# A change to a kernel

A Trainium2 kernel in raw Bass. Each change is traced through the code before it is run; then its result is given, and at the end why.

## The inputs

From the reference program:

~~~python
D_MODEL = 2048
BATCH = 1
SEQ = 512
DEPTH = 1
DEC_BATCH = 1
DEC_SEQ = 32
PAST_LEN = 512
CHUNK = 64
Q_BLOCK = 128
SB_HEAD_DIM = 128
SB_WIDTH = D_MODEL // 2
SB_HEADS = SB_WIDTH // SB_HEAD_DIM
RW_HEAD_DIM = 64
RW_WIDTH = D_MODEL // 2
RW_HEADS = RW_WIDTH // RW_HEAD_DIM
RW_DECAY_RANK = 64
RW_A_RANK = 64
RW_GATE_RANK = 128
RW_PROJ = 3 * RW_WIDTH + RW_DECAY_RANK + RW_A_RANK + RW_GATE_RANK
RW_SPLITS = [RW_WIDTH, 2 * RW_WIDTH, 3 * RW_WIDTH, 3 * RW_WIDTH + RW_DECAY_RANK,
             3 * RW_WIDTH + RW_DECAY_RANK + RW_A_RANK]
N_BRANCH = 2
IN_PROJ = 3 * SB_WIDTH + RW_PROJ + N_BRANCH * D_MODEL
IN_SPLITS = [SB_WIDTH, 2 * SB_WIDTH, 3 * SB_WIDTH, 3 * SB_WIDTH + RW_PROJ,
             3 * SB_WIDTH + RW_PROJ + D_MODEL]
PEER_HEADS = 8
PEER_NKEYS = 128
PEER_EXPERTS = PEER_NKEYS * PEER_NKEYS
PEER_QDIM = 256
PEER_HALF = PEER_QDIM // 2
PEER_TOPK = 16
PEER_TOKEN_BLOCK = 128
RMS_EPS = 1e-6
GN_EPS = 64e-5
~~~

The reference program's inputs, by name, type and shape:

~~~text
x_prompt: float32 [1, 512, 2048]
x_sample: float32 [1, 32, 2048]
cache_sb_k: float32 [1, 1, 512, 8, 128]
cache_sb_v: float32 [1, 1, 512, 8, 128]
state_rwkv_wkv: float32 [1, 1, 16, 64, 64]
state_rwkv_shift: float32 [1, 1, 1, 3328]
norm1_g: float32 [1, 2048]
w_in: float32 [1, 2048, 10496]
rw_mu: float32 [1, 3328]
rw_w0: float32 [1, 1024]
rw_w2: float32 [1, 64, 1024]
rw_a0: float32 [1, 1024]
rw_a2: float32 [1, 64, 1024]
rw_g2: float32 [1, 128, 1024]
rw_k_k: float32 [1, 1024]
rw_k_a: float32 [1, 1024]
rw_r_k: float32 [1, 16, 64]
rw_ln_g: float32 [1, 1024]
rw_ln_b: float32 [1, 1024]
w_branch_sb: float32 [1, 1024, 2048]
w_branch_rw: float32 [1, 1024, 2048]
w_out: float32 [1, 2048, 2048]
norm2_g: float32 [1, 2048]
peer_wq: float32 [1, 2048, 2048]
peer_k1: float32 [1, 128, 128]
peer_k2: float32 [1, 128, 128]
peer_u: float32 [1, 16384, 2048]
peer_v: float32 [1, 16384, 2048]
final_norm_g: float32 [2048]
~~~

## The kernel

This version passes the check below. Parts that the changes do not touch are left out, as marked.

~~~python
from contextlib import ExitStack
import numpy as np
import concourse.bass as bass
from concourse import mybir
F32 = mybir.dt.float32
F32R = mybir.dt.float32r
U32 = mybir.dt.uint32
I32 = mybir.dt.int32
ACT = mybir.ActivationFunctionType
ALU = mybir.AluOpType
AX_X = mybir.AxisListType.X
P = 128
D = 2048
KB = D // P
SEQ, DEC, PAST = 512, 32, 512
T = SEQ + DEC
H2 = T // 2
HEADS = 8
RW = 1024
PAIRS = RW // P
CH = 64
# ... lines 22 to 35 left out
C_N1, C_N2, C_NF = C_MUG + 1, C_MUG + 1 + KB, C_MUG + 1 + 2 * KB
# ... lines 37 to 63 left out
CST_AT = {}
_n = 0
for _k, _v in constants().items():
    CST_AT[_k] = (_n, _v.shape[1])
# ... lines 68 to 77 left out
    def __init__(self, eng, sem, steps, i, credit=0):
        self.credit = credit
        self.eng, self.sem, self.steps, self.i, self.k = eng, sem, steps, i, 0
    def __call__(self, instruction, wait=True):
# ... lines 82 to 89 left out
    def __init__(self, S, raw, hi, lo, base=0):
        self.S, self.raw, self.hi, self.lo, self.base = S, raw, hi, lo, base
        self.loaded = [S["w_loaded0"], S["w_loaded1"]]
        self.hi_done, self.split_done, self.used = S["w_hi"], S["w_split"], S["w_used"]
    def phase(self, base):
        return Stream(self.S, self.raw, self.hi, self.lo, base)
# ... lines 96 to 99 left out
    def load(self, sp, src, c, per=0, i=0):
        sp.wait_ge(self.split_done, 2 * per * i + 2 * (self.base + c) + 2)
        raw = self.raw[:, c % 2, :]
        if len(src.shape) == 3:
            raw = raw.rearrange("p (k n) -> p k n", k=src.shape[1])
        sp.dma_start(raw, src).then_inc(self.loaded[c % 2], 16)
    def split_hi(self, act, c, per=0, i=0):
        act.wait_ge(self.loaded[c % 2], per * 8 * i + 16 * ((self.base + c) // 2 + 1))
        act.wait_ge(self.used, 2 * per * i + 2 * (self.base + c) + 2)
        act.activation(self.hi[:, c % 2, :], self.raw[:, c % 2, :], ACT.Copy).then_inc(self.hi_done, 2)
    def split_lo(self, pool, c, per=0, i=0):
        pool.wait_ge(self.hi_done, 2 * per * i + 2 * (self.base + c) + 2)
        pool.tensor_tensor(self.lo[:, c % 2, :], self.raw[:, c % 2, :], self.hi[:, c % 2, :].bitcast(F32),
                           ALU.subtract).then_inc(self.split_done, 2)
# ... lines 114 to 124 left out
    def ready(self, pe, c, per=0, i=0, half=1):
        pe.wait_ge(self.split_done, 2 * per * i + 2 * (self.base + c) + 5 + half)
    def wait_used(self, eng, c, per=0, i=0, half=1):
# ... lines 128 to 130 left out
        self.A, self.u_d, self.ui, self.uo, self.halves, self.per = A, u_d, ui, uo, halves, per
        self.ni, self.no = ui_slots, uo_slots
        self.kn = KB // halves
        self.first, self.turned0, self.loaded0, self.stored0 = before or (0, 0, [0] * 4, [0] * 4)
# ... lines 135 to 139 left out
        self.after = (self.first + steps // halves, self.turned0 + self.ni + steps,
                      [self.loaded0[b] + 16 * (steps // self.ni) if b < self.ni else self.loaded0[b] for b in range(4)], self.stored_at)
# ... lines 142 to 145 left out
    def load(self, sp, c, i=0):
        sp.wait_ge(self.turned, self.per * i + (self.turned0 + c + 1))
        src = row(self.A["u"], (self.per // self.halves) * i + (self.first + c // self.halves))
        h = c % self.halves
        sp.dma_start(self.ui(c % self.ni), src[:, h * self.kn * P:(h + 1) * self.kn * P]).then_inc(self.loaded[c % self.ni], 16)
    def turn(self, dve, c, i=0):
        a, b = c % self.ni, c % self.no
        dve.wait_ge(self.loaded[a], 16 * (self.per // self.ni) * i + (self.loaded0[a] + 16 * (c // self.ni) + 16))
        dve.wait_ge(self.stored[b], 64 * (self.per // self.no) * i + (self.stored0[b] + 64 * (c // self.no) + 64))
        dve.transpose(self.uo(b).rearrange("p (e k j) -> p e k j", e=4, j=32),
                      self.ui(a).rearrange("p (k e j) -> p e k j", e=4, j=32)).then_inc(self.turned, 1)
    def store(self, sp, c, i=0):
        sp.wait_ge(self.turned, self.per * i + (self.turned0 + c + 1 + self.ni))
        block = row(self.u_d, (self.per // self.halves) * i + (self.first + c // self.halves))
        run, h = self.kn * 32, c % self.halves
# ... lines 161 to 167 left out
def product(pe, pieces, w_hi, w_lo, x_hi, x_lo, blocks, first=True, last=True):
# ... lines 169 to 178 left out
def build(nc, A, O):
    ctx = ExitStack()
    with ctx:
        S = Sems(nc, ctx)
        dram = lambda n, s: nc.dram_tensor(n, s, F32, kind="Internal").ap()
# ... lines 184 to 186 left out
        g_d = dram("g_d", (GB_N, P, NK, GB_T))
        pre_d = dram("pre_d", (PRE, P, TD))
        u_d = dram("u_d", (NK, P, D))
        accs = ctx.enter_context(nc.psum_tensor("accs", [P, 4, 512], F32))
        acc = [accs[:, 2 * b:2 * b + 2, :] for b in range(2)]
        psS = ctx.enter_context(nc.psum_tensor("psS", [P, 2, 512], F32))
        psR = ctx.enter_context(nc.psum_tensor("psR", [P, 2, 512], F32))
        sball = lambda n, s, d=F32: ctx.enter_context(nc.sbuf_tensor(n, s, d))
        par = sball("par", [P, NCOL])
        eps = sball("eps", [P, 2])
        W = Stream(S, sball("raw", [P, 2, D]), sball("whi", [P, 2, D], F32R), sball("wlo", [P, 2, D], F32R))
        counts = {"attention": 4 * HEADS, "rwkv": 6 * PAIRS + 2, "mix": KB, "out": KB, "n2": 2, "retrieval": 2 * PH + TAIL - 2, "gates": 2 * GB_N}
        base, at = {}, 0
# ... lines 200 to 202 left out
        with ExitStack() as front:
# ... lines 204 to 207 left out
                X = ctx1.enter_context(nc.sbuf_tensor("X", [P, KB, T], F32))
                norm(nc, S, "n1", A, par, eps, psS, X, C_N1, src=lambda a, b: A["xT"][:, a:b, :], hi=xh, lo=xl, W=W,
                     ahead=[A["w_in"][0], A["w_in"][8]], then=lambda pe: unit_product(pe, W, 0, acc[0], xh, xl))
            rows = attention(nc, S, A, O, W.phase(0), [A["w_in"][48], A["w_in"][49]], acc, psS, psR, xh, xl, gates_d, o_d, u_d)
            rows = rwkv(nc, S, A, O, W.phase(base["rwkv"]), [A["w_br"][0], A["w_br"][1]], acc, psS, psR, xh, xl, par, eps, gates_d, o_d, u_d, rows)
        with ExitStack() as back:
            sbk = lambda n, s, d=F32: back.enter_context(nc.sbuf_tensor(n, s, d))
            hh, hl = sbk("hh", [P, KB, T], F32R), sbk("hl", [P, KB, T], F32R)
            load_h = lambda a, b: h_d[a:b].rearrange("k p t -> p k t")
            rows = mix(nc, S, A, W.phase(base["mix"]), [A["w_out"][0], A["w_out"][1]], acc, psS, psR, hh, hl, gates_d, o_d, u_d, rows,
                       lambda pe: unit_product(pe, W.phase(base["out"]), 0, acc[0], hh, hl))
            with ExitStack() as ctx2:
                X = ctx2.enter_context(nc.sbuf_tensor("X2", [P, KB, T], F32))
                out_projection(nc, S, A, W.phase(base["out"]), [A["u"][0], A["u"][1]], acc, psS, hh, hl, X, u_d, rows)
                W2 = W.phase(base["n2"])
# ... lines 223 to 239 stand in the diff
        sem = lambda n: S[tag + n]
        block = ctx.enter_context(nc.Block())
        @block.sync
        def _(sp):
# ... lines 244 to 253 stand in the diff
                for c, unit in enumerate(following):
                    W.load(sp, unit, c + 2)
                sp.wait_ge(sem("kept"), 64)
            if out is not None:
                for k in range(KB):
                    sp.wait_ge(sem("scaled"), k + 2)
                    sp.dma_start(out[:, k, :], XT[:, k % 4, :]).then_inc(sem(f"stored{k % 4}"), 16)
                for b in range(4):
# ... lines 262 to 280 stand in the diff
                    act.activation(hi[:, k, :], XT[:, k % 4, :], ACT.Copy).then_inc(sem("hi"), 1)
            if following:
                W.split_hi(act, 2)
        @block.gpsimd
# ... lines 285 to 292 stand in the diff
        def _(pe):
# ... lines 294 to 300 stand in the diff
                                   start=k == 0, stop=k == KB - 1)
                mm.then_inc(sem("summed"), 1)
# ... lines 303 to 305 left out
                    pe.wait_ge(sem("lo"), k + 1)
# ... lines 307 to 313 left out
        def _(dve):
            if tag == "n1":
                dve.memset(eps[:, 0:1], RMS_EPS).then_inc(sem("set"), 1)
                dve.memset(eps[:, 1:2], GN_EPS).then_inc(sem("set"), 1)
# ... lines 318 to 324 stand in the diff
                if k < KB:
                    if k >= 4 and hi is not None:
                        dve.wait_ge(sem("lo"), k - 3)
                    if k >= 4 and out is not None:
                        dve.wait_ge(sem(f"stored{k % 4}"), 16 * (k // 4))
                    dve.scalar_tensor_tensor(XT[:, k % 4, :], X[:, k, :], par[:, gain + k:gain + k + 1], RS[:, :],
                                             ALU.mult, ALU.mult).then_inc(sem("scaled"), 1)
                if hi is not None and k >= 2:
                    dve.wait_ge(sem("scaled"), k)
# ... lines 334 to 339 stand in the diff
    W.ready(pe, c, per, i)
    s = c % 2
    return product(pe, [acc[:, h, 0:H2] for h in range(2)], lambda k: W.hi[:, s, k * P:(k + 1) * P], lambda k: W.lo[:, s, k * P:(k + 1) * P],
                   lambda k, h: xh[:, k, h * H2:(h + 1) * H2], lambda k, h: xl[:, k, h * H2:(h + 1) * H2], KB)
def dense_product(pe, W, c, out, xh, xl, per=0, i=0):
# ... lines 345 to 348 left out
def attention(nc, S, A, O, W, ahead, acc, psS, psR, xh, xl, gates_d, o_d, u_d):
    with ExitStack() as ctx:
        sb = lambda n, s, d=F32: ctx.enter_context(nc.sbuf_tensor(n, s, d))
        cst = {n: sb("at_" + n, [P, P]) for n in ("ident", "negtri", "negones", "before")}
# ... lines 353 to 357 left out
        UI, UO = sb("at_UI", [P, 2, D]), sb("at_UO", [P, 2, D])
        TURNS = AT_ROWS // HEADS
        R = Rows(S, A, u_d, lambda b: UI[:, b, :], lambda b: UO[:, b, :], None, 1, TURNS, HEADS, 2, 2)
# ... lines 361 to 371 left out
        UNITS = 4
# ... lines 373 to 385 left out
            def head(i, last):
                W.load(sp, row(A["w_in"], i + 16), 2, UNITS, i)
                sp.wait_ge(S["at_o_ready"], i + 1)
                sp.dma_start(CK[:, :], A["ckT"][bass.ds(i, 1)].rearrange("a p n -> (a p) n")).then_inc(S["cache_loaded"], 16)
                sp.dma_start(CV[:, :, :], A["cv"][bass.ds(i, 1)].rearrange("a p b n -> (a p) b n")).then_inc(S["cache_loaded"], 16)
                turned(i, last, (0, 1))
                W.load(sp, row(A["w_in"], i + 50), 3, UNITS, i)
                turned(i, last, (2, 3))
                for u in range(2):
                    W.load(sp, ahead[u] if last else row(A["w_in"], i + 1 + 8 * u), 4 + u, UNITS, i)
                    turned(i, last, (4 + 2 * u, 5 + 2 * u))
# ... lines 397 to 401 left out
        def _(pool):
            with pool.Fori(0, HEADS) as i:
                for u in range(UNITS):
                    W.split_lo(pool, u + 2, UNITS, i)
# ... lines 406 to 421 stand in the diff
                for kb in (3, 1):
                    mm = pe.matmul(z_at(kb), KT[:, kb * P:(kb + 1) * P], QT[:, kb * P:SEQ], start=kb == 3, stop=True,
# ... lines 424 to 447 left out
                tri(lambda b: z_at(2, b * P), (2, 3), cols)
                for b in range(5):
# ... lines 450 to 456 stand in the diff
                    pe.matmul(psR[:, 1, kb * P:SEQ], VTM[:, kb, :], WT[:, cols(kb)], start=kb == 0, stop=kb == 3,
                              skip_group_check=True)
                for b in range(4):
# ... lines 460 to 465 stand in the diff
            act.sem_inc(S["at_o_read"], 1)
            act.sem_inc(S["kv_stored"], 16)
            act.sem_inc(S["gate_stored"], 16)
            act.sem_inc(S["o_stored"], 16)
# ... lines 470 to 541 left out
def rwkv(nc, S, A, O, W, ahead, acc, psS, psR, xh, xl, par, eps, gates_d, o_d, u_d, before):
    with ExitStack() as ctx:
        sb = lambda n, s, d=F32: ctx.enter_context(nc.sbuf_tensor(n, s, d))
        EP = S0 + CH + 1
        ident, headones = sb("rw_ident", [P, P]), sb("rw_headones", [P, P])
        cm = sb("rw_chunk", [P, 10, CH])
        lr_mask, npair, npair_T, eye = cm[:, 0:2, :], cm[:, 2, :], cm[:, 3, :], cm[:, 4, :]
# ... lines 549 to 557 left out
        SG, K0 = shared("SG")
        AA, DI = shared("AA")
        CC, MV = shared("CC")
        GG, PP, BV = (sb(n, [P, E]) for n in ("GG", "PP", "BV"))
        AR = sb("AR", [P, 2, EP])
        YY = sb("YY", [P, E])
        TM, TS = sb("TM", [P, 4, 4, P]), sb("TS", [P, 4, CH])
        LTR, MTR = sb("LTR", [P, 9, 2, CH]), sb("MTR", [P, 9, 2, CH])
        TT = sb("TT", [P, 9, 2, CH])
        NT = sb("NT", [P, 9, P])
        ST = sb("ST", [P, 9, CH])
        UO = sb("rw_UO", [P, 2, D // 2])
# ... lines 570 to 572 left out
        UNITS, BASE, GATE0 = 6, 2, 8
        TURNS = 2 * RW_ROWS // PAIRS
        R = Rows(S, A, u_d, lambda b: (LTR.rearrange("p a b n -> p (a b n)"), MTR.rearrange("p a b n -> p (a b n)"),
# ... lines 576 to 582 stand in the diff
        pad = slice(S0, S0 + CH)
# ... lines 584 to 592 left out
        def token_major(j, q, a):
            return TS[rows(q), a, :] if j == 8 else TM[rows(q), j % 4, a, rows(j // 4)]
# ... lines 595 to 598 left out
        def _(sp):
# ... lines 600 to 628 left out
            R.finish(sp)
        @block.gpsimd
# ... lines 631 to 644 stand in the diff
                    if n == KB - 1:
                        mm.then_inc(W.used, 2)
                    yield
# ... lines 648 to 654 stand in the diff
                        yield from project(BASE + u, UNITS, i)
                background = gates()
# ... lines 657 to 703 left out
                def slot(n, *needs):
                    pe.wait_ge(S["rw_r_free"], NR * i + max([n + 1, *(m + 3 for m in needs)]))
# ... lines 706 to 709 left out
                def one(out, lhsT, rhs, start=True, stop=True, check=False):
                    return pe.matmul(out, lhsT, rhs, start=start, stop=stop, skip_group_check=not check)
# ... lines 712 to 762 left out
                for g, slots in enumerate((range(0, 4), range(4, 8), (8,))):
# ... lines 764 to 766 left out
                    for m, j, q in pairs(slots):
                        r = rows(q)
# ... lines 769 to 795 stand in the diff
                for q in range(2):
                    r = rows(q)
# ... lines 798 to 837 left out
            act.sem_inc(S["rw_s_free"], 1)
# ... lines 839 to 918 left out
        def _(dve):
# ... lines 920 to 939 left out
            with dve.Fori(0, PAIRS) as i:
# ... lines 941 to 960 left out
                dve.tensor_scalar(both(T1[:, :]), psS[:, :, 0:EH], 1e-24, None, ALU.max).then_inc(S["rw_s_free"], 1)
# ... lines 962 to 978 left out
                dve.tensor_tensor(both(BV[:, :]), psS[:, :, 0:EH], both(VM[:, 0:E]), ALU.mult).then_inc(S["rw_s_free"], 1)
                rs = Chain(dve, S["rw_steps"], NRS, i)
                counted = [0]
                def ready(n):
                    assert n == counted[0], (n, counted[0])
                    dve.wait_ge(S["rw_r_ready"], NR * i + n + 1)
                    return bank(n)
                def read(instruction):
                    counted[0] += 1
                    instruction.then_inc(S["rw_r_free"], 1)
                def after_read():
                    dve.wait_ge(S["rw_r_free"], NR * i + counted[0] + 2)
                def over(m, n):
                    return m.unsqueeze(1).to_broadcast([P, n, CH])
# ... lines 993 to 1026 left out
                for g, js in enumerate(y_slots):
                    ps, n = ready(p + g), len(js)
                    read(dve.tensor_copy(MV[:, js[0]:js[0] + n, :], slots(ps[:, 0:n * CH], n)))
                for g, (j, n) in enumerate(((0, 4), (4, 4), (8, 1))):
# ... lines 1031 to 1047 stand in the diff
                rs(dve.tensor_tensor(AR[:, 1, smp], AR[:, 1, smp], ps[:, 0:DEC], ALU.add), wait=False)
                rs(dve.tensor_copy(AR[:, 0, smp], ps[:, 64:64 + DEC]), wait=False)
                rs(dve.tensor_tensor(DI[:, 8, :], ps[:, 128:192], eye, ALU.add), wait=False)
# ... lines 1051 to 1079 left out
        sb = lambda n, s, d=F32: ctx.enter_context(nc.sbuf_tensor(n, s, d))
# ... lines 1081 to 1084 left out
        part = lambda n: lambda b: flat_of[:, n * (D // 2):(n + 1) * (D // 2)]
        R = Rows(S, A, u_d, part(0), part(1), before, 2, N, KB // N, 1, 1)
        ps = [(acc[0], acc[1]), (psS, psR)]
# ... lines 1088 to 1177 left out
def out_projection(nc, S, A, W, ahead, acc, psS, mh, ml, X, u_d, before):
    with ExitStack() as ctx:
        sb = lambda n, s, d=F32: ctx.enter_context(nc.sbuf_tensor(n, s, d))
# ... lines 1181 to 1183 left out
        R = Rows(S, A, u_d, lambda b: UI[:, b, :], lambda b: UO[:, b, :], before, 1, 3, KB // N, 3, 3)
# ... lines 1185 to 1242 left out
        def _(dve):
# ... lines 1244 to 1247 left out
            for q in range(4):
                dve.wait_ge(S[f"n1loaded{q}"], 32)
                with dve.Fori(2 * q, 2 * q + 2) as i:
                    for u in range(N):
                        W.wait_used(dve, u, N, i)
                        h = halves(flat(N * i + u))
# ... lines 1254 to 1263 stand in the diff
        IF = sb("IF", [P, 5, 2, TOPK])
        CA, CA2 = sb("CA", [P, 5, TOPK * TOPK]), sb("CA2", [P, 5, TOPK * TOPK])
# ... lines 1266 to 1276 left out
        rows = lambda t: P if t < 4 else DEC
# ... lines 1278 to 1287 left out
            def head(i, last):
                for u in range(2):
                    W.load(sp, row(A["u"], 2 * i + (u + 2)), u + 2, N, i)
                for u in range(2):
                    W.load(sp, row(A["u"], 2 * PH + 2 + u) if last else row(A["w_q"], 2 * i + u + 2), u + 4, N, i)
                    sp.wait_ge(S["tk_q"], N * i + u + 5)
                    sp.dma_start(row(pre_d, 2 * i + (u + 2)), GEL[:, u, :]).then_inc(S[f"tk_kept{u}"], 16)
# ... lines 1295 to 1397 left out
        def _(dve):
# ... lines 1399 to 1474 left out
            dve.tensor_copy(GT[:, :], picked(2)).then_inc(S["tk_gather"], 1)
            dve.wait_ge(S["tk_gather"], 1)
GB_T = 52
GB_N = TD // GB_T
# ... lines 1479 to 1502 stand in the diff
                    W.load(sp, ahead[u] if last else row(A["u"], N * i + c + 2 + TAIL), c + 2, N, i)
                for u in range(2):
# ... lines 1505 to 1511 stand in the diff
                token_block(i, 0, False)
# ... lines 1513 to 1521 stand in the diff
                for c in range(N):
# ... lines 1523 to 1541 stand in the diff
                        pe.wait_ge(S["gm_gelu"], N * i + c + 1)
# ... lines 1543 to 1546 left out
                background = units()
# ... lines 1548 to 1556 stand in the diff
                next(background, None)
        @block.scalar
        def _(act):
# ... lines 1560 to 1566 stand in the diff
                    c = 2 * par + u
                    W.wait_used(act, c, N, i)
                    act.wait_ge(S[f"gm_kept{u}"], 16 * (2 * i + par) + 16)
                    act.activation(GEL[:, u, :], acc[c % 2][:, 0, 0:TD], ACT.Gelu).then_inc(S["gm_gelu"], 1)
# ... lines 1571 to 1577 stand in the diff
                        unit_done(0)
# ... lines 1579 to 1582 left out
def experts(nc, S, A, W, accs, psS, psR, H, load_h, hh, hl, IDX, GT, g_d, pre_d, u_d):
    with ExitStack() as ctx:
        sb = lambda n, s, d=F32: ctx.enter_context(nc.sbuf_tensor(n, s, d))
# ... lines 1586 to 1588 left out
        R, Y = sb("R", [P, GBUF, D]), sb("Y", [P, D])
# ... lines 1590 to 1595 stand in the diff
        ITER = (GROUPS - FIRST) // 2 - 1
        C0 = START + 2 * FIRST
        UNITS = C0 + 2 + N * ITER + 6
# ... lines 1599 to 1604 left out
        for j in range(GROUPS - FIRST):
# ... lines 1606 to 1610 left out
            phases.append((order[:in_u], order[in_u:], len(gathers)))
# ... lines 1612 to 1617 stand in the diff
                W.load(sp, row(A["u"], k), c, N, i)
            def v_unit(c, i, group, half, per=N):
                src = v_units[group, half] if isinstance(group, int) else v_units[bass.ds(group, 1), half].rearrange("g p k n -> (g p) k n")
                W.load(sp, src, c, per, i)
            def gates(group, slot, count):
                sp.wait_ge(S["ex_coef"], count)
                src = g_d.rearrange("b p n t -> p b n t")
# ... lines 1625 to 1628 left out
                sp.dma_start(G[:, slot].rearrange("p b n t -> p b (n t)"), a.rearrange("p b n t -> p b (n t)")).then_inc(S[f"ex_gates{slot}"], 16)
            def kept(group):
                for k in range(2):
# ... lines 1632 to 1642 stand in the diff
            def first_groups(i, last=False):
# ... lines 1644 to 1679 left out
        def _(pool):
# ... lines 1681 to 1700 left out
            for j, (in_u, in_v, _) in enumerate(phases):
# ... lines 1702 to 1710 left out
                lo(c + 3, 0)
# ... lines 1712 to 1717 stand in the diff
                if count is not None:
                    pe.wait_ge(S["ex_coef"], count + 1)
                    if c % 2 == 0:
                        pe.wait_ge(S["ex_added"], 8 * count - 13)
# ... lines 1722 to 1775 left out
                v_products(c + 1, i, 1, 1, g + 1)
# ... lines 1777 to 1785 stand in the diff
                g, k = count // 2, count % 2
# ... lines 1787 to 1835 left out
            for g in range(FIRST, GROUPS - 1):
# ... lines 1837 to 1840 left out
                coef_hi(2 * g + 3)
# ... lines 1842 to 1852 stand in the diff
                if k == 0:
                    dve.wait_ge(S[f"ex_gates{par}"], 16 * (count // 4) + 16)
# ... lines 1855 to 1857 left out
            def coef_lo(count):
                par, k = count // 2 % 2, count % 2
                dve.wait_ge(S["ex_chi"], count + 1)
                dve.tensor_tensor(clo[:, par, k, :], u_bank(count), chi[:, par, k, :].bitcast(F32), ALU.subtract).then_inc(S["ex_coef"], 1)
            def add(half, c, group, per=N, at=0, to=8):
                for d in range(at, to):
                    if per != N and d % 4 == 0:
                        dve.wait_ge(S[f"ex_h{2 * half + d // 4}"], 16)
                    if d % 4 < 3:
                        dve.wait_ge(S["ex_v"], 12 * group + 6 * half + d - d // 4 + 1)
                    else:
                        W.wait_used(dve, c, half=d // 4)
                    h = H[:, 8 * half + d, 0:TD]
                    dve.tensor_tensor(h, v_bank(8 * half + d, per), h, ALU.add).then_inc(S["ex_added"], 1)
# ... lines 1872 to 1921 left out
            dve.wait_ge(S["ex_yt"], 1)
# ... lines 1923 to 1930 stand in the diff
    def blocks(w):
# ... lines 1932 to 1935 left out
    A = {}
# ... lines 1937 to 1960 left out
OUTS = {"kT": (HEADS, P, T), "vT": (HEADS, P, T), "wkvp": (PAIRS, P, CH), "wkvs": (PAIRS, P, CH), "shift": (P, 26, 2), "yT": (P, KB, T)}
# ... lines 1962 to 1966 left out
    A = {n: nc.dram_tensor("in_" + n, a.shape, F32, kind="ExternalInput").ap() for n, a in arrays.items()}
    O = {n: nc.dram_tensor("out_" + n, s, F32, kind="ExternalOutput").ap() for n, s in OUTS.items()}
# ... lines 1969 to 1977 left out
~~~

## The check

Each version is built for the chip and then run in the instruction-level simulator with its race detector on. The run must end, and the outputs must be finite and agree with the reference within bounds. A version can fail by a data race, a semaphore race, a deadlock, NaN or inf, wrong values, a read of memory that it has not written, or a refusal by the build. The simulator fills memory that was never written with NaN and refuses most reads of bytes that still belong to an earlier tile.

## Change 1, to the kernel above

~~~diff
--- before.py
+++ after.py
@@ -223,17 +223,18 @@
                 def two_units(pe):
                     for c in range(2):
                         yield from dense_product(pe, W2, c, acc[c][:, 0, 0:TD], hh, hl)
-                norm(nc, S, "n2", A, par, eps, psS, X, C_N2, hi=hh, lo=hl, keep=load_h, W=W2, then=two_units,
+                norm(nc, S, "n2", A, par, eps, psS, X, C_N2, hi=hh, lo=hl, keep=load_h, summed=True, W=W2, then=two_units,
                      following=[A["w_q"][0], A["w_q"][1]])
             IDX, GT = sbk("IDX", [P, P], U32), sbk("GT", [P, P])
             with ExitStack() as picks:
                 IT = picks.enter_context(nc.sbuf_tensor("IT", [P, 3, TD], F32))
-                retrieval(nc, S, A, W.phase(base["retrieval"]), [A["u"][TAIL], A["u"][TAIL + 1]], acc, psS, psR, hh, hl, IT, IDX, GT, pre_d)
-                gate_matrix(nc, S, A, W.phase(base["gates"]), [A["u"][PRE - 2], A["u"][PRE - 1]], acc, psS, psR, hh, hl, IT, g_d, pre_d)
+                iota = picks.enter_context(nc.sbuf_tensor("iota", [P, P], F32))
+                retrieval(nc, S, A, W.phase(base["retrieval"]), [A["u"][TAIL], A["u"][TAIL + 1]], acc, psS, psR, hh, hl, IT, iota, IDX, GT, pre_d)
+                gate_matrix(nc, S, A, W.phase(base["gates"]), [A["u"][PRE - 2], A["u"][PRE - 1]], acc, psS, psR, hh, hl, IT, iota, g_d, pre_d)
             H = sbk("H", [P, KB, T])
             experts(nc, S, A, W.phase(base["experts"]), accs, psS, psR, H, load_h, hh, hl, IDX, GT, g_d, pre_d, u_d)
-            norm(nc, S, "nf", A, par, eps, psS, H, C_NF, out=O["yT"])
-def norm(nc, S, tag, A, par, eps, ps, X, gain, src=None, hi=None, lo=None, out=None, W=None, ahead=(), keep=None, then=None, following=()):
+            norm(nc, S, "nf", A, par, eps, psS, H, C_NF, out=O["yT"], summed=True)
+def norm(nc, S, tag, A, par, eps, ps, X, gain, src=None, hi=None, lo=None, out=None, W=None, ahead=(), keep=None, then=None, following=(), summed=False):
     with ExitStack() as ctx:
         sb = lambda n, s, d=F32: ctx.enter_context(nc.sbuf_tensor(tag + n, s, d))
         SQ, RS, XT, ones = sb("SQ", [P, 2, T]), sb("RS", [P, T]), sb("XT", [P, 4, T]), sb("ones", [P, P])
@@ -244,10 +245,11 @@
             if src is not None:
                 for q in range(4):
                     sp.dma_start(X[:, 4 * q:4 * q + 4, :], src(4 * q, 4 * q + 4)).then_inc(sem(f"loaded{q}"), 16)
+                    if q == 2:
+                        W.load(sp, ahead[0], 0)
             if tag == "n1":
                 sp.dma_start(par[:, :], A["par"]).then_inc(sem("par"), 16)
-            for c, unit in enumerate(ahead):
-                W.load(sp, unit, c)
+                W.load(sp, ahead[1], 1)
             if keep is not None:
                 for q in range(4):
                     sp.dma_start(keep(4 * q, 4 * q + 4), X[:, 4 * q:4 * q + 4, :]).then_inc(sem("kept"), 16)
@@ -262,19 +264,21 @@
                     sp.wait_ge(sem(f"stored{b}"), 16 * KB // 4)
         @block.scalar
         def _(act):
-            for k in range(0 if keep is not None else KB):
+            for k in range(0 if summed else KB):
                 if src is not None and k % 4 == 0:
                     act.wait_ge(sem(f"loaded{k // 4}"), 16)
                 if k >= 2:
                     act.wait_ge(sem("summed"), k - 1)
                 act.activation(SQ[:, k % 2, :], X[:, k, :], ACT.Square).then_inc(sem("square"), 1)
-            if keep is None:
+                if ahead and k == 11:
+                    W.split_hi(act, 0)
+            if not summed:
                 act.wait_ge(sem("summed"), KB)
             act.wait_ge(sem("set"), 3 if tag == "n1" else 1)
             act.activation(RS[:, :].rearrange("p (h t) -> p h t", h=2), ps[:, :, 0:H2], ACT.Sqrt,
                            bias=eps[:, 0:1], scale=1.0 / D).then_inc(sem("square"), 1)
-            for c in range(len(ahead)):
-                W.split_hi(act, c)
+            if ahead:
+                W.split_hi(act, 1)
             if hi is not None:
                 for k in range(KB):
                     act.wait_ge(sem("scaled"), k + 2)
@@ -285,8 +289,7 @@
         def _(pool):
             if ahead:
                 W.start_pool(pool)
-                for c in range(len(ahead)):
-                    W.split_lo(pool, c)
+                W.split_lo(pool, 0)
             if following:
                 W.split_lo(pool, 2)
         @block.tensor
@@ -294,7 +297,7 @@
             if ahead:
                 W.start_pe(pe)
             pe.wait_ge(sem("set"), 3 if tag == "n1" else 1)
-            for k in range(0 if keep is not None else KB):
+            for k in range(0 if summed else KB):
                 pe.wait_ge(sem("square"), k + 1)
                 for half in range(2):
                     mm = pe.matmul(ps[:, half, 0:H2], ones[:, :], SQ[:, k % 2, half * H2:(half + 1) * H2],
@@ -318,7 +321,7 @@
             dve.memset(ones[:, :], 1.0).then_inc(sem("set"), 1)
             if tag == "n1":
                 dve.wait_ge(sem("par"), 16)
-            dve.wait_ge(sem("square"), 1 if keep is not None else KB + 1)
+            dve.wait_ge(sem("square"), 1 if summed else KB + 1)
             dve.reciprocal(RS[:, :], RS[:, :]).then_inc(sem("scaled"), 1)
             dve.wait_ge(sem("scaled"), 1)
             for k in range(KB + 2):
@@ -334,6 +337,8 @@
                     dve.wait_ge(sem("hi"), k - 1)
                     dve.tensor_tensor(lo[:, k - 2, :], XT[:, (k - 2) % 4, :], hi[:, k - 2, :].bitcast(F32),
                                       ALU.subtract).then_inc(sem("lo"), 1)
+            if ahead:
+                W.split_lo(dve, 1)
 def row(t, k):
     return t[k] if isinstance(k, int) else t[bass.ds(k, 1)].rearrange("a p n -> (a p) n")
 def unit_product(pe, W, c, acc, xh, xl, per=0, i=0):
@@ -406,16 +411,17 @@
         @block.tensor
         def _(pe):
             pe.sem_inc(S["at_o_ready"], 1)
-            pe.wait_ge(S["at_cst"], 64)
-            pe.wait_ge(S["pad_set"], 1)
-            with pe.Fori(0, HEADS) as i:
+            def head(i, first):
                 def project(u):
                     pe.wait_ge(S["at_acc_free"], UNITS * i + u + 1)
                     for mm in unit_product(pe, W, u, acc[u % 2], xh, xl, UNITS, i):
                         pass
                     mm.then_inc(W.used, 2)
-                for u in range(1, 3):
+                for u in range(1 if first else 0, 3):
                     project(u)
+                if first:
+                    pe.wait_ge(S["at_cst"], 64)
+                    pe.wait_ge(S["pad_set"], 1)
                 pe.wait_ge(S["at_acc_free"], UNITS * i + 4)
                 pe.wait_ge(S["cache_loaded"], 32 * i + 32)
                 pe.wait_ge(S["at_o_read"], i + 1)
@@ -450,7 +456,6 @@
                     mm = tri(lambda _: zbank["B"][:, 256 + 32 * b:288 + 32 * b], range(b, 5), smp)
                 mm.then_inc(S["tri_ready"], 1)
                 tri(lambda b: z_at(0, b * P), (0, 1, 2, 3), cols).then_inc(S["tri_ready"], 1)
-                project(UNITS)
                 pe.wait_ge(S["vtm_evac"], 2 * i + 2)
                 pe.wait_ge(S["wt_ready"], 4 * i + 4)
                 for kb in range(4):
@@ -460,6 +465,9 @@
                     pe.matmul(psS[:, 0, 0:DEC], CV[:, b, :], WT[:, smp(b)], start=b == 0, stop=False)
                 pe.matmul(psS[:, 0, 0:DEC], VTM[0:DEC, 4, :], WT[0:DEC, smp(4)], start=False,
                           stop=True).then_inc(S["at_o_ready"], 1)
+            head(0, True)
+            with pe.Fori(1, HEADS) as i:
+                head(i, False)
         @block.scalar
         def _(act):
             act.sem_inc(S["at_acc_free"], 2)
@@ -576,7 +584,7 @@
                                        TT.rearrange("p a b n -> p (a b n)"), NT.rearrange("p a n -> p (a n)"))[b][:, 0:D // 2],
                  lambda b: UO[:, b, :] if b < 2 else TM[:, 2 * b - 4:2 * b - 2].rearrange("p t a n -> p (t a n)"),
                  before, 2, TURNS, PAIRS, 4, 4)
-        NS, NPV, NGV, NRS, NR = 12, 24, 5, 18, 50
+        NS, NPV, NGV, NRS, NR = 12, 24, 5, 22, 50
         both = lambda t: t.rearrange("p (h t) -> p h t", h=2)
         rows = lambda hh: slice(CH * hh, CH * hh + CH)
         bank = lambda n: psR[:, n % 2, :]
@@ -631,14 +639,18 @@
         def _(pool):
             with pool.Fori(0, PAIRS) as i:
                 for u in range(UNITS):
+                    if u == 2:
+                        pool.wait_ge(S["rw_prep"], NPV * i + 5)
+                    if u == 3:
+                        pool.wait_ge(S["rw_prep"], NPV * i + 14)
+                    if u == 4:
+                        pool.wait_ge(S["rw_s_free"], NS * i + 6)
                     W.split_lo(pool, BASE + u, UNITS, i)
             for u in range(2):
                 W.split_lo(pool, BASE + UNITS * PAIRS + u)
         @block.tensor
         def _(pe):
             pe.sem_inc(S["rw_lora"], 1)
-            pe.wait_ge(S["rw_cst"], 64)
-            pe.wait_ge(S["rw_set"], 9)
             def project(c, per, i):
                 pe.wait_ge(S["rw_acc_free"], per * i + c + 1)
                 for n, mm in enumerate(unit_product(pe, W, c, acc[c % 2], xh, xl, per, i)):
@@ -648,7 +660,10 @@
             def run(steps):
                 for _ in steps:
                     pass
+            run(project(0, 0, 0))
             run(project(1, 0, 0))
+            pe.wait_ge(S["rw_cst"], 64)
+            pe.wait_ge(S["rw_set"], 9)
             with pe.Fori(0, PAIRS) as i:
                 def gates():
                     for u in range(3, 6):
@@ -769,27 +784,31 @@
                         one(o[r, m * P:m * P + CH], TT[r, j, 1, :], token_major(j, q, 0))
                         mm = one(o[r, m * P + CH:(m + 1) * P], TT[r, j, 1, :], MV[r, j, :])
                     filled(mm)
-                for q in range(2):
-                    slot(p + 5 + q, p + 3)
+                def places(n, x, t):
+                    for hh in range(2):
+                        q = x ^ hh
+                        yield bank(n)[rows(hh), t * CH:(t + 1) * CH], bank(n)[rows(hh), 256 + t * CH:256 + (t + 1) * CH], rows(q), 4 * hh + t, q
+                for x in range(2):
+                    slot(p + 5 + x, p + 3)
                     pass_waits()
-                    o, s = bank(p + 5 + q), rows(q)
-                    for hh in range(2):
-                        for t in range(4):
-                            j, r = 4 * hh + t, rows(hh)
-                            one(o[r, t * CH:(t + 1) * CH], NT[s, j, 0:CH], LTR[s, j, 1, :])
-                            one(o[r, 256 + t * CH:256 + (t + 1) * CH], NT[s, j, CH:P], LTR[s, j, 1, :], stop=False)
-                            mm = one(o[r, 256 + t * CH:256 + (t + 1) * CH], token_major(j, q, 3), MTR[s, j, 1, :], start=False)
+                    for t in range(4):
+                        for o, _, s, j, q in places(p + 5 + x, x, t):
+                            one(o, NT[s, j, 0:CH], LTR[s, j, 1, :])
+                        for _, o, s, j, q in places(p + 5 + x, x, t):
+                            one(o, NT[s, j, CH:P], LTR[s, j, 1, :], stop=False)
+                        for _, o, s, j, q in places(p + 5 + x, x, t):
+                            mm = one(o, token_major(j, q, 3), MTR[s, j, 1, :], start=False)
                     filled(mm)
-                for q in range(2):
-                    slot(p + 7 + q)
+                for x in range(2):
+                    slot(p + 7 + x)
                     pass_waits()
-                    o, s = bank(p + 7 + q), rows(q)
-                    for hh in range(2):
-                        for t in range(4):
-                            j, r = 4 * hh + t, rows(hh)
-                            one(o[r, t * CH:(t + 1) * CH], NT[s, j, 0:CH], token_major(j, q, 1))
-                            one(o[r, 256 + t * CH:256 + (t + 1) * CH], token_major(j, q, 2), token_major(j, q, 3), stop=False)
-                            mm = one(o[r, 256 + t * CH:256 + (t + 1) * CH], token_major(j, q, 1), NT[s, j, CH:P], start=False)
+                    for t in range(4):
+                        for o, _, s, j, q in places(p + 7 + x, x, t):
+                            one(o, NT[s, j, 0:CH], token_major(j, q, 1))
+                        for _, o, s, j, q in places(p + 7 + x, x, t):
+                            one(o, token_major(j, q, 2), token_major(j, q, 3), stop=False)
+                        for _, o, s, j, q in places(p + 7 + x, x, t):
+                            mm = one(o, token_major(j, q, 1), NT[s, j, CH:P], start=False)
                     filled(mm)
                 slot(p + 9, p + 4)
                 pass_waits()
@@ -1031,17 +1050,24 @@
                     ps = ready(p + 2 + g)
                     read(dve.tensor_scalar(NT[:, j:j + n, :], slots(ps[:, 0:n * P], n), -1.0, None, ALU.mult))
                 chunks = lambda t, q: t.rearrange("p (t q n) -> p t q n", q=2, n=CH)[:, :, q, :]
-                for q in range(2):
-                    ps = ready(p + 5 + q)
-                    o = chunks(AR[:, 1, 0:SEQ], q)
-                    rs(dve.tensor_tensor(o, o, slots(ps[:, 0:256], 4), ALU.add), wait=False)
-                    read(dve.tensor_copy(chunks(AR[:, 0, 0:SEQ], q), slots(ps[:, 256:512], 4)))
-                for q in range(2):
-                    ps = ready(p + 7 + q)
-                    rs(dve.tensor_tensor(DI[:, q:8:2, :], slots(ps[:, 0:256], 4), over(eye, 4), ALU.add), wait=False)
-                    end = PP[:, (q + 1) * CH - 1:SEQ:2 * CH]
-                    read(dve.tensor_tensor(K0[:, q:8:2, :], slots(ps[:, 256:512], 4),
-                                           end.unsqueeze(2).to_broadcast([P, 4, CH]), ALU.mult))
+                for x in range(2):
+                    ps = ready(p + 5 + x)
+                    for hh in range(2):
+                        r, q = rows(hh), x ^ hh
+                        o = chunks(AR[r, 1, 0:SEQ], q)
+                        rs(dve.tensor_tensor(o, o, slots(ps[r, 0:256], 4), ALU.add), wait=False)
+                        last = dve.tensor_copy(chunks(AR[r, 0, 0:SEQ], q), slots(ps[r, 256:512], 4))
+                    read(last)
+                for x in range(2):
+                    ps = ready(p + 7 + x)
+                    for hh in range(2):
+                        r, q = rows(hh), x ^ hh
+                        rs(dve.tensor_tensor(DI[r, q:8:2, :], slots(ps[r, 0:256], 4),
+                                             eye[r, :].unsqueeze(1).to_broadcast([CH, 4, CH]), ALU.add), wait=False)
+                        end = PP[r, (q + 1) * CH - 1:SEQ:2 * CH]
+                        last = dve.tensor_tensor(K0[r, q:8:2, :], slots(ps[r, 256:512], 4),
+                                                 end.unsqueeze(2).to_broadcast([CH, 4, CH]), ALU.mult)
+                    read(last)
                 ps = ready(p + 9)
                 send = PP[:, S0 + DEC - 1:S0 + DEC]
                 smp = slice(S0, S0 + DEC)
@@ -1254,10 +1280,10 @@
                         dve.tensor_tensor(h, acc[u][:, :, 0:H2], h, ALU.add).then_inc(S["wo_sum"], 1)
                         for c in range(1 + u):
                             R.turn(dve, u + c, i)
-def retrieval(nc, S, A, W, ahead, acc, psS, psR, hh, hl, IT, IDX, GT, pre_d):
+def retrieval(nc, S, A, W, ahead, acc, psS, psR, hh, hl, IT, iota, IDX, GT, pre_d):
     with ExitStack() as ctx:
         sb = lambda n, s, d=F32: ctx.enter_context(nc.sbuf_tensor(n, s, d))
-        ident, iota = sb("tk_ident", [P, P]), sb("tk_iota", [P, P])
+        ident = sb("tk_ident", [P, P])
         QT, KEYS = sb("tk_QT", [P, 2, T]), sb("KEYS", [P, 2, NK])
         SC, SC2 = sb("SC", [P, 1, 5, 2, NK]), sb("SC2", [P, 5, 2, NK])
         V, I = sb("V", [P, 5, 2, TOPK]), sb("I", [P, 5, 2, TOPK], U32)
@@ -1479,24 +1505,24 @@
 TAIL = 2 + 2 * PH + 8
 START = 2
 PRE = TAIL + 2 * GB_N + START
-def gate_matrix(nc, S, A, W, ahead, acc, psS, psR, hh, hl, IT, g_d, pre_d):
+def gate_matrix(nc, S, A, W, ahead, acc, psS, psR, hh, hl, IT, iota, g_d, pre_d):
     with ExitStack() as ctx:
         sb = lambda n, s, d=F32: ctx.enter_context(nc.sbuf_tensor(n, s, d))
-        iota = sb("gm_iota", [P, P])
-        ONE = sb("ONE", [P, 3, 4, 2, P])
+        ONE = sb("ONE", [P, 4, 4, 2, P])
         STG = sb("STG", [P, 2, NK, GB_T])
         GEL = sb("GEL", [P, 2, TD])
         QUADS, N = GB_T // 4, 4
         STEPS = [2, 2, 3, 2, 3, 2, 3, 2, 3, 2, 3, 2, 3]
         ITER = GB_N // 2
         MIDDLE = QUADS // 2
-        bank = lambda q: (psS, psR)[q % 4 // 2][:, q % 2, :]
-        def turn(q, n):
-            return q + 1 if q >= n else max(x for x in range(QUADS) if x % n == q) + 1 - QUADS + n
+        SLOT = [*range(4)] * 3 + [1]
+        bank = lambda q: (psS, psR)[SLOT[q] // 2][:, SLOT[q] % 2, :]
+        def turn(q):
+            users = [x for x in range(q - QUADS, q) if SLOT[x] == SLOT[q]]
+            return max(users) + 1 + QUADS
         block = ctx.enter_context(nc.Block())
         @block.sync
         def _(sp):
-            sp.dma_start(iota[:, :], A["cst"][:, CST_AT["iota"][0]:CST_AT["iota"][0] + P]).then_inc(S["gm_cst"], 16)
             def token_block(i, par, last):
                 for u in range(2):
                     c = 2 * par + u
@@ -1505,7 +1531,7 @@
                     c = 2 * par + u
                     sp.wait_ge(S["gm_gelu"], N * i + c + 3)
                     sp.dma_start(row(pre_d, N * i + c + TAIL), GEL[:, u, :]).then_inc(S[f"gm_kept{u}"], 16)
-                sp.wait_ge(S["gm_evac"], QUADS * (2 * i + par + 1) + 4)
+                sp.wait_ge(S["gm_evac"], QUADS * (2 * i + par + 2))
                 sp.dma_start(g_d[bass.ds(2 * i + par, 1)].rearrange("a p n t -> (a p) (n t)"),
                              STG[:, par].rearrange("p n t -> p (n t)")).then_inc(S[f"gm_stored{par}"], 16)
             with sp.Fori(0, ITER - 1) as i:
@@ -1513,9 +1539,6 @@
                 token_block(i, 1, False)
             token_block(ITER - 1, 0, False)
             token_block(ITER - 1, 1, True)
-            for n in range(2):
-                sp.wait_ge(S[f"gm_stored{n}"], 16 * ITER + 16)
-                sp.wait_ge(S[f"gm_kept{n}"], 16 * GB_N + 16)
         @block.gpsimd
         def _(pool):
             with pool.Fori(0, ITER) as i:
@@ -1523,19 +1546,18 @@
                     W.split_lo(pool, c + 2, N, i)
         @block.vector
         def _(dve):
-            dve.wait_ge(S["gm_cst"], 16)
             with dve.Fori(0, GB_N) as i:
                 for q in range(QUADS):
-                    dve.wait_ge(S["gm_summed"], QUADS * i + turn(q, 3))
+                    dve.wait_ge(S["gm_summed"], QUADS * i + turn(q))
                     for j in range(4):
                         tok = bass.ds(GB_T * i + 4 * q + j, 1)
-                        dve.tensor_scalar(ONE[:, q % 3, j, 0, :], iota[:, :], IT[:, 0, tok], IT[:, 2, tok], ALU.is_equal, ALU.mult)
+                        dve.tensor_scalar(ONE[:, SLOT[q], j, 0, :], iota[:, :], IT[:, 0, tok], IT[:, 2, tok], ALU.is_equal, ALU.mult)
                     four = IT[:, 1, bass.ds(GB_T * i + 4 * q, 4)].unsqueeze(2).to_broadcast([P, 4, P])
-                    dve.tensor_tensor(ONE[:, q % 3, :, 1, :], iota[:, :].unsqueeze(1).to_broadcast([P, 4, P]), four,
+                    dve.tensor_tensor(ONE[:, SLOT[q], :, 1, :], iota[:, :].unsqueeze(1).to_broadcast([P, 4, P]), four,
                                       ALU.is_equal).then_inc(S["gm_onehot"], 1)
         @block.tensor
         def _(pe):
-            pe.sem_inc(S["gm_summed"], 3)
+            pe.sem_inc(S["gm_summed"], QUADS)
             with pe.Fori(0, ITER) as i:
                 def units():
                     for c in range(N):
@@ -1548,9 +1570,9 @@
                 for par in range(2):
                     for q in range(QUADS):
                         pe.wait_ge(S["gm_onehot"], QUADS * (2 * i + par) + q + 1)
-                        pe.wait_ge(S["gm_evac"], QUADS * (2 * i + par) + turn(q, 4))
+                        pe.wait_ge(S["gm_evac"], QUADS * (2 * i + par) + turn(q))
                         for j in range(4):
-                            mm = pe.matmul(bank(q)[:, j * P:(j + 1) * P], ONE[:, q % 3, j, 1, :], ONE[:, q % 3, j, 0, :], start=True, stop=True)
+                            mm = pe.matmul(bank(q)[:, j * P:(j + 1) * P], ONE[:, SLOT[q], j, 1, :], ONE[:, SLOT[q], j, 0, :], start=True, stop=True)
                         mm.then_inc(S["gm_summed"], 1)
                         for _ in range(STEPS[q]):
                             next(background)
@@ -1560,7 +1582,7 @@
             for n in range(2):
                 act.sem_inc(S[f"gm_stored{n}"], 16)
                 act.sem_inc(S[f"gm_kept{n}"], 16)
-            act.sem_inc(S["gm_evac"], 4)
+            act.sem_inc(S["gm_evac"], QUADS)
             act.sem_inc(S["gm_gelu"], 2)
             def token_block(i, par):
                 def unit_done(u):
@@ -1571,7 +1593,7 @@
                     W.split_hi(act, c + 2, N, i)
                 act.wait_ge(S[f"gm_stored{par}"], 16 * i + 16)
                 for q in range(QUADS):
-                    act.wait_ge(S["gm_summed"], QUADS * (2 * i + par) + q + 4)
+                    act.wait_ge(S["gm_summed"], QUADS * (2 * i + par + 1) + q + 1)
                     act.activation(STG[:, par, :, 4 * q:4 * q + 4], bank(q).rearrange("p (t n) -> p n t", t=4),
                                    ACT.Copy).then_inc(S["gm_evac"], 1)
                     if q == MIDDLE:
@@ -1590,6 +1612,10 @@
         HD, identr = sb("HD", [P, P]), sb("identr", [P, P], F32R)
         GROUPS = NK // 2
         N = 8
+        even, odd = R[:, 0, 0:T], R[:, 0, D // 2:D // 2 + T]
+        squares = [R[:, 1, 0:T], R[:, 1, D // 2:D // 2 + T], R[:, 2, 512:512 + T], R[:, 2, 1280:1280 + T]]
+        square_at = lambda d: (even, odd)[d] if d < 2 else squares[(d - 2) % 4]
+        all_ones = R[:, 2, 0:P]
         v_units = v_rows(A)
         block = ctx.enter_context(nc.Block())
         FIRST = PRE // 2
@@ -1612,6 +1638,10 @@
             gathers += order
             dotted, summed = dotted + nu, summed + nv
         assert dotted == P and summed == P, (dotted, summed)
+        def gates_stored(eng):
+            for n in range(2):
+                eng.wait_ge(S[f"gm_stored{n}"], 16 * (GB_N // 2) + 16)
+                eng.wait_ge(S[f"gm_kept{n}"], 16 * GB_N + 16)
         @block.sync
         def _(sp):
             def u_unit(c, i, k):
@@ -1632,11 +1662,12 @@
                     sp.wait_ge(S["ex_gelu"], 2 * group + k + 1)
                     sp.dma_start(GE[:, k, :], row(pre_d, 2 * group + k)).then_inc(S[f"ex_kept{k}"], 16)
             a, w = CST_AT["ident"]
+            for h in range(2):
+                v_unit(2 + h, 0, 0, h)
+            gates_stored(sp)
             kept(0)
             gates(0, 0, 1)
             sp.dma_start(Y[:, 0:P], A["cst"][:, a:a + w]).then_inc(S["ex_cst"], 16)
-            for h in range(2):
-                v_unit(2 + h, 0, 0, h)
             for k in range(START):
                 sp.wait_ge(S["ex_early"], k + 1)
                 sp.dma_start(row(pre_d, PRE - START + k), early[:, k, :]).then_inc(S["ex_early_kept"], 16)
@@ -1712,6 +1743,11 @@
                 gather(len(in_v) - 1 if in_v else 0)
                 lo(c + 3, 1)
             assert issued[0] == len(gathers)
+            for d in range(2, KB, 2):
+                pool.wait_ge(S["ex_square"], d + 1)
+                if d > 2:
+                    pool.wait_ge(S["ex_even"], d // 2 - 1)
+                pool.tensor_tensor(even, even, square_at(d), ALU.add).then_inc(S["ex_even"], 1)
         @block.tensor
         def _(pe):
             def u_products(c, i, count=None):
@@ -1777,9 +1813,14 @@
             with pe.Fori(0, ITER) as i:
                 groups(i)
             groups(ITER, 1)
+            for part, (x, sem) in enumerate(((even, "ex_even"), (odd, "ex_odd"))):
+                pe.wait_ge(S[sem], KB // 2 - 1)
+                for half in range(2):
+                    pe.matmul(psS[:, half, 0:H2], all_ones, x[:, half * H2:(half + 1) * H2], start=part == 0, stop=part == 1)
         @block.scalar
         def _(act):
             act.sem_inc(S["ex_gelu"], 2)
+            gates_stored(act)
             act.wait_ge(S["ex_cst"], 16)
             act.activation(identr[:, :], Y[:, 0:P], ACT.Copy).then_inc(S["ex_ident"], 1)
             def kept(count):
@@ -1842,11 +1883,17 @@
                 unit_done(c + 2)
                 unit_done(c + 3)
                 gather_gelu(g + 1 - FIRST)
+            for d in range(KB):
+                act.wait_ge(S["ex_added"], 16 * (GROUPS - 1) + d + 5)
+                if d >= 6:
+                    act.wait_ge(S[("ex_even", "ex_odd")[d % 2]], (d - 4) // 2)
+                act.activation(square_at(d), H[:, d, :], ACT.Square).then_inc(S["ex_square"], 1)
         @block.vector
         def _(dve):
             dve.sem_inc(S["ex_coef"], 2)
             dve.sem_inc(S["ex_added"], 4)
             dve.sem_inc(S["gx_done"], GBUF)
+            gates_stored(dve)
             dve.wait_ge(S["ex_ident"], 1)
             def scale(count):
                 par, k = count // 2 % 2, count % 2
@@ -1923,8 +1970,17 @@
             for b in range(4):
                 h = H[:, 4 * b:4 * b + 4, TD:T]
                 dve.tensor_tensor(h, accs[:, b, :].rearrange("p (k t) -> p k t", k=4), h, ALU.add)
-            add(0, UNITS - 2, GROUPS - 1)
-            add(1, UNITS - 1, GROUPS - 1)
+            dve.memset(all_ones, 1.0)
+            def odd_squares(d):
+                dve.wait_ge(S["ex_square"], d + 1)
+                if d > 3:
+                    dve.wait_ge(S["ex_odd"], (d - 3) // 2)
+                dve.tensor_tensor(odd, odd, square_at(d), ALU.add).then_inc(S["ex_odd"], 1)
+            for d in range(KB):
+                add(d // 8, UNITS - 2 + d // 8, GROUPS - 1, at=d % 8, to=d % 8 + 1)
+                if d >= 5 and d % 2:
+                    odd_squares(d - 2)
+            odd_squares(KB - 1)
 def layout(x):
     c = np.ascontiguousarray
     f = lambda a: np.asarray(a)
~~~

### Trace

1. Hunks in order.
 - `norm` calls: flag `summed` replaces `keep` as the skip test, and `iota` moves to the shared `picks` scope.
 - `norm` body: unit 0 of W is loaded and hi-split earlier. Its lo split stays on Pool, and unit 1's lo split moves to Vector (`w_hi`, `w_split`).
 - `attention` PE: head 0 is peeled and `project(UNITS)` removed.
 - `rwkv`: NRS 18 to 22, three Pool waits, an extra `project(0, 0, 0)`, and `places` changing which quadrants pair in psR banks, with matching Vector reads.
 - `gate_matrix`: four ONE slots, SLOT, `turn`, offsets of 13, closing waits removed.
 - `experts`: `gates_stored`, v loads moved up, squares built in R, final sum into psS.

2. Load nesting. `W.load(sp, ahead[1], 1)` is indented under `if tag == "n1"`, so n2 and nf with an empty `ahead` never index it. Its wait is split_done >= 4; unit 0's is >= 2. `ready` for c=0 wants 6 and each split adds 2, so the start value is 4. Both loads proceed.

3. Flag `summed`. For nf, Scalar skips the squares, waits `set` >= 1 and issues Sqrt; Vector waits `square` >= 1. One increment meets one wait. psS must then hold the sums, checked in step 10.

4. The lo split of the first two units. Pool runs `W.split_lo(pool, 0)`, waiting w_hi >= 2 and adding 2 to w_split. Vector runs `W.split_lo(dve, 1)`, waiting w_hi >= 4 and adding 2 to the same w_split. Can Vector's increment come first? Vector's earlier waits are `scaled`, `hi`, `lo`, `par` and `square`. Scalar, which feeds them, waits on `loaded`, `summed`, `set`, `w_loaded` and `w_used`, and printed `split_hi` never waits on w_split. PE's square sums wait on `square` and `set`. Sync's load of unit 1 needs only 4. No printed path leads from Pool's completed subtraction of unit 0 to Vector's of unit 1.

5. Who waits between those values? `then=lambda pe: unit_product(pe, W, 0, ...)` calls `W.ready(pe, 0)`, that is w_split >= 6. From 4, Pool's +2 gives 6, and Vector's +2 alone also gives 6. PE then reads `W.lo[:, 0]`, which only Pool's increment covers. Before the change both increments came from Pool, unit 0 first. Timing favours Pool, since Vector comes after sixteen scaled tiles, but timing is not an order. This wait can be met by different increments.

6. Attention. `range(1 if first else 0, 3)` is (1, 2) for head 0, whose unit 0 norm already did, and (0, 1, 2) afterwards. Unit 4i+4 therefore runs at the start of head i+1, with the same at_acc_free threshold 4(i+1)+1. At i=7 the split of c=5 wants w_used >= 56+10+2 = 68 = 4+2*32, reached by units 0..31. Unit 32 becomes rwkv's `project(0, 0, 0)`. rw_acc_free already had to reach 2 for project(1), so 1 is met.

7. Rwkv placement. For x=0, hh=0 uses q=0 and hh=1 uses q=1; x=1 swaps them. Outputs use partitions 0..63 and 64..127, which are different quadrants, and the Trainium skill's PSUM page lets one bank serve different column tiles. Does a start wipe an open group? A start clears only its own quadrants, and within a half the order is low start, high start, high accumulate. Nothing intervenes. Vector reads with the same `x ^ hh` and matching start partitions. Four more `rs` calls give 22. The last read of each bank signals free.

8. Pool waits `rw_prep` 5 and 14 and `rw_s_free` 6 depend on omitted lines; their thresholds cannot be confirmed here.

9. Gate matrix. turn(0): slot 0 was last used at x=-5, giving 9; from a start of 13, block i-1's q=8 gives 13i+9. turn(1): x=-1 gives 13. turn(4)=14. turn(12): x=9 gives 23. All match. Scalar waits 13(b+1)+q+1, and sync waits 13(b+2) after all 13 evacuations. iota is loaded in retrieval under the same name and its scope outlives both blocks; the loading line is omitted.

10. Experts. gm_stored reaches 16+4*16 = 80 and gm_kept 16+8*16 = 144, equal to the waits. Pool has no such wait; its splits follow Scalar's hi split, which is behind `gates_stored(act)`, but whether a gather precedes them is omitted. Square d waits ex_added >= 16*63+d+5, which is 4+16*63+(d+1). Buffers: d=6 wants ex_even >= 1, which consumed d=2. d=15 wants ex_odd >= 5, which consumed d=11. Pool gives 7 even additions, Vector 7 odd ones (3 to 15). odd_squares(3) runs after add 5, so Scalar at d=7 is freed. `all_ones` is set before the first final add, and PE sees it through ex_added, ex_square and ex_even. Whether v_bank(15) is in psS is omitted.

11. Weighing. Slot counts, square buffers and the moved projection all close. The riskiest access that stays open is PE's read of `W.lo[:, 0]` in the first norm: w_split >= 6 can be satisfied by an unordered Vector increment as well as by Pool's. It occurs in the first block, ahead of anything else doubtful. The forecast is a semaphore race there.

Verdict before the run: it fails with a semaphore race (chance of passing: 38 in 100).

### Result

The version failed with a semaphore race.

~~~text
SemaphoreRace: DVE (I-394) increments semaphore 103:w_split from 6 to 8 and is not ordered after PE (I-196)'s wait for it >= 6, which can be met by Pool (I-142) (incremented it to 6) and also by this update: on hardware the wait may pass after either.
~~~

## Trying a fix

Steps 4 and 5 found it: PE (I-196) is the `W.ready(pe, 0)` wait for `w_split` >= 6, Pool (I-142) the counted increment, and DVE (I-394) the unordered 6-to-8 increment of `W.split_lo(dve, 1)`. Vector must first wait for Pool's 6.

~~~diff
--- before.py
+++ after.py
@@ -339,4 +339,5 @@
                                       ALU.subtract).then_inc(sem("lo"), 1)
             if ahead:
+                dve.wait_ge(W.split_done, 6)
                 W.split_lo(dve, 1)
 def row(t, k):
~~~

Before Vector's increment only Pool can bring `w_split` to 6, so the new wait orders the 6-to-8 step after the one that PE counts. Pool's split needs only the loaded and hi-split unit 0, neither of which waits for this Vector step, so no cycle appears. The split stays on Vector. What remains open is a hidden second fault: the `rw_prep` thresholds, or the final matmuls into psS, whose last bank use rests on left-out lines. Chance of passing: 80 in 100.

The patched version passed the check.

The patched version passed in the simulator and was not run on a chip. The wait cures the fault: Vector's subtraction and its increment now follow Pool's, and the split stays on Vector. "Vector must first wait for Pool's 6" is too strong, since an order after PE's wait would also do. What is given up is any overlap of the two low splits.

## Why change 1 failed

An increment that a wait for at least a count did not count is safe when it is ordered after the wait, or after the increments that the wait counted; the race detector applies this rule. Before the change Pool made both low splits in unit order, so each value of the counter stood for one known split.

On a chip, PE could read `W.lo[:, 0]` before Pool had written it if Pool's subtraction ended after Vector's. The Trainium skill's architecture page says engines run in parallel and synchronize only through semaphores, so the code permits harm. Vector's split comes after its whole scaling loop, which makes that order unlikely; not run.

The trace in hindsight. The forecast was right. Step 5 decided it, on the absence of order shown in step 4. One small claim in step 6 is false: "Unit 4i+4 therefore runs at the start of head i+1, with the same at_acc_free threshold 4(i+1)+1" fails for i = 7, where no head 8 exists; the step itself then sends unit 32 to rwkv, where the wait is on `rw_acc_free` >= 1. Step 4's list of Scalar's waits leaves out `scaled`, on which the printed `act.wait_ge(sem("scaled"), k + 2)` waits; in the printed lines Vector increments it, so the conclusion stands. Steps 8, 9 and 10 left doubts on omitted lines: the `rw_prep` and `rw_s_free` thresholds, the line that loads `iota`, the gathers, and where `v_bank(15)` lies. The patched version keeps all of those lines and passes the check, which settles them for the simulator only.

To carry over. When one of several increments of a shared counter moves to another engine, take each wait on that counter and check whether the moved increment, alone or with others, could help reach its value without being one that the wait is meant to count. If it could, find what orders it after that wait or after the increments that the wait counts; for a wait for at least a count, either order is enough.
